# A change to a kernel

A Trainium2 kernel in raw Bass. Each change is traced through the code before it is run; then its result is given, and at the end why.

## The inputs

From the reference program:

~~~python
D_MODEL = 1024
BATCH = 1
SEQ = 256
DEPTH = 2
DEC_BATCH = 8
DEC_SEQ = 4
PAST_LEN = 2048
PAGE_SIZE = 128
RET_HEADS = 8
RET_DK = 64
RET_DV = 128
GLA_HEADS = 4
GLA_DK = 128
GLA_DV = 256
GLA_GATE_RANK = 16
GLA_GATE_NORM = 16.0
RWKV_HEADS = 16
RWKV_HD = 64
RWKV_W = RWKV_HEADS * RWKV_HD
RWKV_DECAY_RANK = 64
RWKV_A_RANK = 64
RWKV_GATE_RANK = 128
RWKV_GN_EPS = 64e-5
D_FF = 2816
N_EXPERTS = 8
TOP_K = 2
N_BRANCH = 3
CHUNK = 64
ROPE_BASE = 10000.0
EPS = 1e-6
RET_PROJ = 2 * RET_HEADS * RET_DK + 2 * RET_HEADS * RET_DV
GLA_PROJ = 2 * GLA_HEADS * GLA_DK + 2 * GLA_HEADS * GLA_DV + GLA_GATE_RANK
RWKV_PROJ = 3 * RWKV_W + RWKV_DECAY_RANK + RWKV_A_RANK + RWKV_GATE_RANK
MERGE_COLS = N_BRANCH * D_MODEL
IN_COLS = RET_PROJ + GLA_PROJ + RWKV_PROJ + MERGE_COLS
kernel_name = 'hybrid_retention_rwkv7_gla_decoder_step'
~~~

The reference program's inputs, by name, type and shape:

~~~text
x_prompt: float32 [1, 256, 1024]
x_sample: float32 [8, 4, 1024]
state_ret: float32 [2, 8, 8, 64, 128]
state_gla: float32 [2, 8, 4, 128, 256]
state_rwkv: float32 [2, 8, 16, 64, 64]
state_shift: float32 [2, 8, 3328]
norm_mix: float32 [2, 1024]
norm_ffn: float32 [2, 1024]
w_in: float32 [2, 1024, 12560]
gla_gk_up: float32 [2, 16, 512]
gla_gk_bias: float32 [2, 512]
gla_norm_w: float32 [2, 256]
rwkv_mu: float32 [2, 3328]
rwkv_w0: float32 [2, 1024]
rwkv_w_up: float32 [2, 64, 1024]
rwkv_a0: float32 [2, 1024]
rwkv_a_up: float32 [2, 64, 1024]
rwkv_g_up: float32 [2, 128, 1024]
rwkv_kk_scale: float32 [2, 1024]
rwkv_ka: float32 [2, 1024]
rwkv_rk: float32 [2, 16, 64]
rwkv_ln_w: float32 [2, 1024]
rwkv_ln_b: float32 [2, 1024]
w_branch: float32 [2, 3, 1024, 1024]
w_out: float32 [2, 1024, 1024]
ffn_w1: float32 [1, 1024, 2816]
ffn_w3: float32 [1, 1024, 2816]
ffn_w2: float32 [1, 2816, 1024]
moe_router: float32 [1, 1024, 8]
moe_w1: float32 [1, 8, 1024, 2816]
moe_w3: float32 [1, 8, 1024, 2816]
moe_w2: float32 [1, 8, 2816, 1024]
norm_final: float32 [1024]
~~~

## The kernel

This version passes the check below. Parts that the changes do not touch are left out, as marked.

~~~python
from contextlib import ExitStack, contextmanager
import numpy as np
import concourse.bass as bass
from concourse import mybir
F32 = mybir.dt.float32
U32 = mybir.dt.uint32
U8 = mybir.dt.uint8
ALU = mybir.AluOpType
ACT = mybir.ActivationFunctionType
D = 1024
DEPTH = 2
NP = 256
NB, NT = 8, 4
NS = NB * NT
T = NP + NS
TILE = 128
PAST = 2048
KT = D // 128
RET_H, RET_DK, RET_DV = 8, 64, 128
GLA_H, GLA_DK, GLA_DV, GLA_RANK = 4, 128, 256, 16
RW_H, RW_HD = 16, 64
RW_COLS = 3328
NLORA = 2
RW_SLABS = RW_COLS // 128
FF = 2816
FT = FF // 128
NE = 8
# ... lines 28 to 31 left out
EPS = 1e-6
GN_EPS = 64e-5
KAPPA = float(np.exp(-0.5))
RING = 8
SIDE_BEGUN = 6
WORK = 16032
# ... lines 38 to 51 left out
    return sum(g for g, n in STREAM[:p] if place < n)
UP_SLABS = 2 * FT
DOWN_SLABS = 24
HALF = T // 2
PAIRS_UP, PAIRS_DOWN = KT // 2, FT // 2
FF_SLABS = UP_SLABS + DOWN_SLABS
V_MIX, V_FFN, V_GKB, V_GNW, V_MU, V_W0, V_A0, V_KKS, V_KA, V_RK, V_LNW, V_LNB, NV = (
# ... lines 59 to 61 left out
GT = NS // 2
UP = NP + GT + CH
LEVELS64 = LEVELS[:-1]
def constants():
# ... lines 66 to 70 left out
    c["eps"] = np.tile(np.array([EPS, 1e-12, GN_EPS, 0.0]), (128, 1))
# ... lines 72 to 114 left out
    off, at = 0, {}
    for k, v in c.items():
        at[k] = (off, v.shape[1])
# ... lines 118 to 127 left out
    first, first_x, second = m[0][rows, :CH], m[0].T[rows, :CH], m[1][rows, :CH]
    m += [x[rows, :CH] for x in m[:len(LEVELS64)]] + [x.T[rows, :CH] for x in m[:len(LEVELS64)]]
    m += [first_x, first_x, first_x & sample, (first & sample)[:, :GT], (second & sample)[:, :GT]]
    row, tok = rows[:, None], np.arange(GT)[None, :]
# ... lines 132 to 147 left out
        sig = Signals(nc, name)
        with nc.Block() as block:
            yield block, sig
def rep(ap, axis, n):
    shape = list(ap.shape)
    return ap.unsqueeze(axis).to_broadcast(shape[:axis] + [n] + shape[axis:])
def wide(ap, n):
    return ap.to_broadcast(list(ap.shape[:-1]) + [n])
def build(nc, xT_in, w_mix, w_lora, w_rank, w_gkup, vec_in, vecf_in, router_in, w_ff, s_ret, s_gla, s_rw,
# ... lines 157 to 159 left out
    xT = sb("xT", [128, KT, T])
    hT = sb("hT", [128, KT, T])
    merged = sb("merged", [128, KT, T])
    proj = sb("proj", [128, 24, T])
    y_ret = sb("y_ret", [128, KT, T])
    y_gla = sb("y_gla", [128, KT, T])
    ring = sb("ring", [128, RING, KT, 128])
    lora_w = sb("lora_w", [128, KT, 272])
    gkup = sb("gkup", [16, 512])
    vec = sb("vec", [128, NV])
# ... lines 170 to 175 left out
    work = sb("work", [128, WORK])
    psum = nc.alloc_psum_tensor("psum", [128, 8 * 512], F32)
    bank = [psum[:, 512 * i:512 * i + 512] for i in range(8)]
# ... lines 179 to 181 left out
    ident, ones, headones, eye64 = cst("ident"), cst("ones"), cst("headones"), cst("eye64")
    headmean = cst("headmean")
    eps, tiny, gn_eps = (cst("eps")[:, i:i + 1] for i in range(3))
# ... lines 185 to 196 left out
    def settle(eng):
        eng.sem_inc(settled, 1)
    def grant(eng, *sems, by=1):
        for sem in sems:
            eng.sem_inc(sem, by)
    class Work:
        def __init__(self, region=None):
            self.at, self.region = 0, work[:, :] if region is None else region
        def __call__(self, *dims):
            n = int(np.prod(dims))
            assert self.at + n <= self.region.shape[1], (self.at, n)
            ap = self.region[:, self.at:self.at + n]
            self.at += n
            if len(dims) == 1:
                return ap
            names = [f"d{i}" for i in range(len(dims))]
            return ap.rearrange(f"p ({' '.join(names)}) -> p {' '.join(names)}", **dict(zip(names, dims)))
# ... lines 214 to 222 left out
    class Between:
# ... lines 224 to 235 left out
        def __call__(self, n, narrow=False):
            self.narrow = narrow
            for _ in range(n):
                next(self.products, None)
    settled = nc.alloc_semaphore(name="settled")
# ... lines 241 to 246 stand in the diff
            w = Work()
            self.cum, self.shin, self.shout = w(4, T), w(RW_SLABS, NB), w(RW_SLABS, 1 + NB)
            self.end = w.at
    slab_in = [nc.alloc_semaphore(name=f"slab_in{s}") for s in range(RING)]
    slab_done = nc.alloc_semaphore(name="slab_done")
    rank_in = [nc.alloc_semaphore(name=f"rank_in{s}") for s in range(2)]
    wr = lora_w[:, :, :].rearrange("p k n -> p (k n)")[:, 0:512].rearrange("p (s n) -> p s n", s=2)
    def rw_slab(n):
        if n in RW_ORDER[0]:
            return merged[:, 2 + RW_ORDER[0].index(n), :]
# ... lines 257 to 267 left out
    def load_first_group(sp, p, start=0):
        before = STREAM[p - 1][1] if p else 0
# ... lines 270 to 282 left out
    def load_ff_slab(sp, e, j, s, done, n=KT):
# ... lines 284 to 296 left out
    FIRST, MIDDLE, LAST_TWO = bank[0:6:3], bank[1:6:3], bank[2:6:3]
    def flat(ap):
        return ap.rearrange("p n t -> p (n t)")
    def sum_tiles(region, n, blocks):
        return (region[:, i, 0:128 * blocks].rearrange("p (k m) -> p k m", m=128) for i in range(n))
    def block_group(out, weights, x, ready=lambda k: None):
        for k in range(PAIRS_UP):
# ... lines 304 to 310 stand in the diff
        block_group(x[:, 2 * HALF:3 * HALF], a1[:, 0:4], h[:, 0:4, 0:HALF], lambda k: ready(k))
        block_group(x[:, 0:HALF], a1[:, 4:8], h[:, 4:8, 0:HALF], lambda k: ready(k + 4))
        pe.wait_ge(sig("wsum"), 4 * q + 3)
# ... lines 314 to 319 stand in the diff
        block_group(y[:, HALF:2 * HALF], s3, t3).then_inc(sig("middle_ps"), 1)
        pe.wait_ge(sig("wsum"), 4 * q + 4)
        block_group(z[:, 0:HALF], s4, h[:, 4:8, HALF:T])
        block_group(z[:, HALF:2 * HALF], a2[:, 4:8], t4).then_inc(slab_done, 2)
    def weight_sums(eng, op, sig, n, sums, blocks):
        (a11, a12), (a21, a22) = blocks
        s1, s2, s3, s4 = sums
        op.tensor_tensor(s1, a21, a22, ALU.add).then_inc(sig("wsum"), 1)
        op.tensor_tensor(s3, a11, a21, ALU.subtract).then_inc(sig("wsum"), 1)
        eng.wait_ge(sig("wsum"), 4 * n + 1)
        op.tensor_tensor(s2, s1, a11, ALU.subtract).then_inc(sig("wsum"), 1)
        eng.wait_ge(sig("wsum"), 4 * n + 3)
        op.tensor_tensor(s4, a12, s2, ALU.subtract).then_inc(sig("wsum"), 1)
    def activation_sums(dve, sig, n, out, lo, hi):
        t1, t2, t3, t4 = (out[:, i] for i in range(4))
        b11, b12, b21, b22 = lo[:, :, 0:HALF], lo[:, :, HALF:T], hi[:, :, 0:HALF], hi[:, :, HALF:T]
        nc.vector.tensor_tensor(t1, b12, b11, ALU.subtract).then_inc(sig("xsum"), 1)
        dve.wait_ge(sig("xsum"), n + 1)
        nc.vector.tensor_tensor(t2, b22, t1, ALU.subtract).then_inc(sig("xsum"), 1)
        nc.vector.tensor_tensor(t3, b22, b12, ALU.subtract).then_inc(sig("xsum"), 1)
        dve.wait_ge(sig("xsum"), n + 2)
        nc.vector.tensor_tensor(t4, b21, t2, ALU.subtract).then_inc(sig("xsum"), 1)
    def combine(dve, sig, q, done, c, first):
        two = lambda b: b[:, 0:2 * HALF].rearrange("p (n t) -> p n t", n=2)
        dve.wait_ge(sig("first"), q + 1)
        nc.vector.tensor_tensor(c[:, 0:5:4, :], two(FIRST[q % 2]), rep(first, 1, 2), ALU.add).then_inc(sig("u2"), 1)
        dve.wait_ge(sig("u2"), q + 1)
        dve.wait_ge(sig("middle_ps"), q + 1)
        nc.vector.tensor_tensor(c[:, 5:7, :], two(MIDDLE[q % 2]), rep(c[:, 4, :], 1, 2), ALU.add).then_inc(sig("u34"), 1)
        dve.wait_ge(sig("u34"), q + 1)
# ... lines 350 to 355 stand in the diff
        nc.scalar.activation(tail[:, :, 1:], ps[:, SAMPLE].rearrange("p (b t) -> p b t", t=NT), ACT.Copy)
        nc.scalar.activation(tail[:, :, 0:1], kept.shin[:, slab, :].unsqueeze(2), ACT.Copy)
        nc.scalar.activation(kept.shout[:, slab, 0:1], ps[:, NP - 1:NP], ACT.Copy)
        return nc.scalar.activation(kept.shout[:, slab, 1:1 + NB], ps[:, NP + NT - 1:T:NT], ACT.Copy)
    def mix_row(dve, sig, n, row, step, mu, out):
        nc.vector.tensor_tensor(step[:, 0:ROW - 1], row[:, 0:ROW - 1], row[:, 1:ROW],
                                ALU.subtract).then_inc(sig("step"), 1)
        dve.wait_ge(sig("step"), n + 1)
        nc.vector.scalar_tensor_tensor(out=out[:, 0:NP], in0=step[:, 0:NP], scalar=mu,
                                       in1=row[:, 1:1 + NP], op0=ALU.mult, op1=ALU.add)
        tail = slice(1 + NP, ROW)
        nc.vector.scalar_tensor_tensor(
# ... lines 368 to 370 left out
            op0=ALU.mult, op1=ALU.add).then_inc(sig("mixed"), 1)
# ... lines 372 to 374 left out
    def retention(nc, block, sig, layer, projected):
        w = Work()
        w.at = Kept().end
# ... lines 378 to 386 left out
        o, osq, lnv, rs = w(2, T), w(2, T), w(2, T), w(2, T)
# ... lines 388 to 393 left out
        PAIRS = RET_H // 2
        @block.sync
        def _(sp):
            def pair(i, load_next):
                sp.wait_ge(sig("stored"), i * 32 + 32)
                sp.dma_start(st, s_ret[layer, i]).then_inc(sig("state"), 16)
                sp.wait_ge(sig("fin"), i + 1)
                sp.dma_start(ret_p[layer, i], fin).then_inc(sig("stored"), 16)
                sp.wait_ge(sig("stS"), i * 2 + 2)
                sp.dma_start(ret_s[layer, i], st).then_inc(sig("stored"), 16)
                load_next()
# ... lines 405 to 408 left out
            sp.wait_ge(sig("stored"), PAIRS * 32 + 32)
        @block.tensor
        def _(pe):
            pe.wait_ge(projected("evacuated"), 4)
            pe.wait_ge(projected("taken"), 11)
# ... lines 414 to 490 left out
        def _(act):
            grant(act, sig("evac"), by=2)
            with act.Fori(0, PAIRS) as i:
                def evacuate(j):
                    act.wait_ge(slab_done, i * 6 + (slabs_before(layer, S_GLA) + j + 1))
                    settle(act)
                    nc.scalar.activation(proj[:, slabs_of_head(i)[j], :], B[6 + j % 2][:, 0:T],
                                         ACT.Silu if j >= 4 else ACT.Copy,
                                         scale=1.0 if j else GLA_DK ** -0.5).then_inc(sig("evac"), 1)
# ... lines 500 to 523 left out
                nc.scalar.activation(rs, lnv, ACT.Exp, scale=-0.5).then_inc(sig("rs"), 1)
# ... lines 525 to 528 left out
        def _(dve):
            grant(dve, sig("y"))
            with dve.Fori(0, PAIRS) as i:
# ... lines 532 to 568 left out
                dve.wait_ge(sig("rs"), i + 1)
                nc.vector.tensor_tensor(c1, o, rs, ALU.mult).then_inc(sig("on"), 1)
# ... lines 571 to 574 left out
    def gated_linear(nc, block, sig, layer, retained):
        w = Work()
        kept = Kept()
        w.at, cum = kept.end, kept.cum
# ... lines 579 to 586 left out
        o, osq, lnv, rs = w(2, T), w(2, T), w(T), w(T)
        row, step = w(2, ROW), w(2, ROW)
# ... lines 589 to 605 left out
        def _(sp):
# ... lines 607 to 628 left out
            sp.wait_ge(sig("row"), RW_SLABS)
            sp.dma_start(shift_out[layer], kept.shout).then_inc(sig("stored"), 16)
            sp.wait_ge(sig("stored"), GLA_H * 32 + 16)
        @block.tensor
        def _(pe):
            mm, transpose = nc.tensor.matmul, nc.tensor.transpose
            rw = Between([(lambda n=n: (pe.wait_ge(sig("row"), n + 1), slab_arrived(pe, S_RW, n // 6, n % 6)),
# ... lines 636 to 725 left out
            pe.wait_ge(sig("row"), GLA_H * 6 + 1)
# ... lines 727 to 800 left out
        def _(dve):
            tt, stt, pred = nc.vector.tensor_tensor, nc.vector.scalar_tensor_tensor, nc.vector.copy_predicated
# ... lines 803 to 915 left out
    def rwkv(nc, block, sig, layer):
# ... lines 917 to 932 left out
        MT, Sm, Qe, S = w(3, CH), w(3, CH), w(3, CH), w(4, CH)
# ... lines 934 to 938 left out
        o, oc, osq, lnv, rs = w(T), w(T), w(T), w(T), w(T)
# ... lines 940 to 965 left out
        def window(g, first=0):
# ... lines 967 to 1280 left out
        def _(act):
            cp = ACT.Copy
            def ac(out, in_, func, **kw):
                return nc.scalar.activation(out, in_, func, **kw)
            def sigmoids(i):
# ... lines 1286 to 1291 left out
                ac(a, LORA_A[:, 0:T], ACT.Sigmoid, bias=vec[:, V_A0 + i:V_A0 + i + 1]).then_inc(sig("sw"), 1)
# ... lines 1293 to 1300 left out
            def key_scale(i):
                nc.scalar.preload_act_table_set("natural_log_exp_and_others")
                act.wait_ge(sig("kk_ps"), i + 1)
                ac(lnk, P1[:, 0:T], ACT.Ln, bias=tiny).then_inc(sig("lnk"), 1)
                act.wait_ge(sig("lnk"), i + 1)
                ac(rsk, lnk, ACT.Exp, scale=-0.5).then_inc(sig("rsk"), 1)
            def decays(i):
# ... lines 1308 to 1310 left out
                ac(e_ex, dex, ACT.Exp, scale=-KAPPA).then_inc(sig("e"), 1)
                ac(eend, dend, ACT.Exp, scale=-KAPPA).then_inc(sig("eend"), 1)
# ... lines 1313 to 1316 left out
                ac(d[:, 4:], cum[:, NP + NT - 1:T:NT], ACT.Exp, scale=-KAPPA).then_inc(sig("ec"), 1)
# ... lines 1318 to 1338 left out
            def squares(i):
                act.wait_ge(sig("oc"), i + 1)
                ac(osq, oc, ACT.Square).then_inc(sig("osq"), 1)
            def rstd(i):
                act.wait_ge(sig("var_ps"), i + 1)
                ac(lnv, E[:, 0:T], ACT.Ln, bias=gn_eps).then_inc(sig("lnv"), 1)
                act.wait_ge(sig("lnv"), i + 1)
                ac(rs, lnv, ACT.Exp, scale=-0.5).then_inc(sig("rs"), 1)
# ... lines 1347 to 1382 left out
        def _(dve):
            tt, stt, ts = nc.vector.tensor_tensor, nc.vector.scalar_tensor_tensor, nc.vector.tensor_scalar
# ... lines 1385 to 1432 left out
            def decayed_states(i):
# ... lines 1434 to 1439 left out
                tt(dgm, rep(eye64, 1, 3), wide(edec[i % 2][:, 1:4].unsqueeze(2), CH), ALU.mult).then_inc(sig("dgm"), 1)
# ... lines 1441 to 1445 left out
            def clear_inverse(i):
                copy(X, rep(eye64, 1, 6))
                copy(XT, rep(eye64, 1, 6)).then_inc(sig("eye"), 1)
            def start_inverse(i):
                dve.wait_ge(sig("X_init_ps"), i + 1)
                dve.wait_ge(sig("eye"), i + 1)
                pred(by_head(X), rep(first_mask, 2, 2), SCORES2[:, :, 0:3 * CH].rearrange("p h (c s) -> p c h s", c=3)).then_inc(sig("X"), 1)
                pred(Po, rep(sample_mask[3], 1, 2), SCORES2[:, :, 3 * CH + GT:3 * CH + 2 * GT]).then_inc(sig("Po"), 1)
# ... lines 1454 to 1456 left out
                pred(Po, rep(sample_mask[4], 1, 2), SCORES2[:, :, 3 * CH + 3 * GT:4 * CH]).then_inc(sig("Ps"), 1)
                dve.wait_ge(sig("A_ps"), i + 1)
                pred(by_head(XT[:, 0:4]), rep(rep(mask64(1), 1, 2), 1, 2), score_units(0, 0)).then_inc(sig("XT"), 1)
            def mask_scores(i):
                tt(by_head(bPb[:, :, 1]), score_units(0, 1), rep(rep(cst("causal64"), 1, 2), 1, 2), ALU.mult)
                tt(PkPr.rearrange("p (c h) m s -> p c h (m s)", h=2),
                   SCORES[:, :, 2 * 128:4 * 128].rearrange("p h (c x) -> p c h x", c=2),
                   rep(rep(cst("strict_causal64"), 1, 2), 1, 2), ALU.mult).then_inc(sig("Pk"), 1)
            def level(i, n):
# ... lines 1466 to 1470 left out
                pred(XT[:, 0:4], rep(mask64(LEVELS64[n + 1]), 1, 4), u(W[:, NP:2 * NP], 4)).then_inc(sig("X"), 1)
# ... lines 1472 to 1475 left out
            def side_gate(i):
                dve.wait_ge(slab_done, i * 4 + (slabs_before(layer, S_SIDE) + 3))
                tt(merged[:, i, :], SIDE_BANK[0][:, 0:T], gate[:, 0, :], ALU.mult).then_inc(sig("side_used"), 1)
# ... lines 1479 to 1502 left out
            def final_state(i):
# ... lines 1504 to 1507 left out
                dve.sem_inc(sig("S"), 1)
# ... lines 1509 to 1515 left out
            def norm(i):
                dve.wait_ge(sig("rs"), i + 1)
# ... lines 1518 to 1528 left out
            copy(Po, rep(eye64[:, GT:2 * GT], 1, 2)).then_inc(sig("padded"), 1)
# ... lines 1530 to 1591 left out
    def mix_out(nc, block, sig, layer, delta):
        w = Work()
        gate, part, sq = w(4, T), w(2, T), w(2, T)
        lnv, rs = w(T), w(T)
        act1, hid = w(2, T), w(FT, T)
        wsum = w(2, 4, PAIRS_UP * 128)
        def down_sums(n):
            return wsum[:, n // 2 % 2].rearrange("p i m -> p (i m)")[:, 1024 * (n % 2):1024 * (n % 2) + 1024].rearrange(
                "p (i m) -> p i m", i=4)
        spare = Work(y_gla[:, :, :].rearrange("p k t -> p (k t)"))
        quad, first_product = spare(2, 7, HALF), spare(2, HALF)
        xsum_up = Work(y_ret[:, :, :].rearrange("p k t -> p (k t)"))(4, PAIRS_UP, HALF)
        xsum_down = Work(proj[:, :, :].rearrange("p k t -> p (k t)"))(4, PAIRS_DOWN, HALF)
        SUM, OUT, LG = bank[7], bank[4:7], bank[0]
        dense = layer == 0
        FF0 = slabs_before(layer, len(STREAM))
        @block.sync
        def _(sp):
            load_group(sp, S_RW_OUT, 1)
            load_first_group(sp, S_OUT)
            if dense:
# ... lines 1613 to 1623 stand in the diff
        @block.tensor
        def _(pe):
            def logits(k):
                if k == 0:
                    pe.wait_ge(sig("router"), 1)
                pe.wait_ge(sig("mixed"), k + 1)
                last = nc.tensor.matmul(LG[0:NE, 0:T], router[:, k, :], xT[:, k, :], start=(k == 0), stop=(k == KT - 1))
# ... lines 1631 to 1645 left out
            for s in range(RING):
                slab_arrived(pe, S_OUT, 0, s)
                if s >= 3:
                    pe.wait_ge(sig("mixed"), s - 2)
                for k in range(KT):
                    if s == 0:
                        pe.wait_ge(sig("merged"), k + 1)
# ... lines 1653 to 1657 left out
            pe.wait_ge(sig("summed"), KT - 1)
# ... lines 1659 to 1662 left out
            nc.tensor.matmul(SUM[:, 0:T], ones, sq[:, 1, :], start=False, stop=True).then_inc(sig("sum"), 1)
# ... lines 1664 to 1666 left out
            if dense:
                for f in range(FT):
                    for n in (2 * f, 2 * f + 1):
                        arrived(pe, n % RING, n // RING)
                    if f >= 2:
                        pe.wait_ge(sig("taken"), f - 1)
                    seven_products(pe, sig, f, ring[:, 2 * f % RING], ring[:, (2 * f + 1) % RING],
                                   sum_tiles(wsum[:, f % 2], 4, 4), xsum_up, hT,
                                   lambda k: f == 0 and pe.wait_ge(sig("normed"), k + 1))
                for n in range(DOWN_SLABS):
# ... lines 1677 to 1683 left out
                    if begin:
                        pe.wait_ge(sig("taken"), q - 1)
                    if n < 6:
                        pe.wait_ge(sig("product"), pairs[-1] + PAIRS_DOWN + 1)
                        pe.wait_ge(sig("xsum"), 4 * n + 8)
                    for k, p in enumerate(pairs):
# ... lines 1690 to 1692 left out
                        in_halves(x[:, 2 * HALF:3 * HALF], blocks[:, 0, k], lo[:, 0:HALF], opens, False)
                        in_halves(x[:, 0:HALF], blocks[:, 1, k], hi[:, 0:HALF], False, False)
                        if k == 0:
                            pe.wait_ge(sig("wsum"), 4 * (FT + n) + 3)
                        last = in_halves(x[:, HALF:2 * HALF], s2[:, k], t2, False, closes)
                        if closes:
                            last.then_inc(sig("first_ps"), 1)
                        in_halves(y[:, 0:HALF], s1[:, k], t1, opens, False)
                        last = in_halves(y[:, HALF:2 * HALF], s3[:, k], t3, False, closes)
                        if closes:
                            last.then_inc(sig("middle_ps"), 1)
                        if k == 0:
                            pe.wait_ge(sig("wsum"), 4 * (FT + n) + 4)
# ... lines 1706 to 1711 stand in the diff
            def square(n):
                act.wait_ge(sig("mixed"), n + 1)
                if n % KT >= 2:
                    act.wait_ge(sig("summed"), n - 1 - n // KT)
                ac(sq[:, n % 2, :], xT[:, n % KT, :], ACT.Square).then_inc(sig("square"), 1)
            for m in range(KT):
# ... lines 1718 to 1721 left out
                ps = bank[6 + n] if n < OUT_EARLY else bank[n % 4]
# ... lines 1723 to 1726 left out
            act.wait_ge(sig("sum"), 1)
            ac(lnv, SUM[:, 0:T], ACT.Ln, scale=1.0 / D, bias=eps).then_inc(sig("lnv"), 1)
            act.wait_ge(sig("lnv"), 1)
            ac(rs, lnv, ACT.Exp, scale=-0.5).then_inc(sig("rs"), 1)
            if dense:
                for q in range(FT + KT // 2):
# ... lines 1733 to 1735 left out
                    ac(first_product[:, q % 2, :], FIRST[q % 2][:, 2 * HALF:3 * HALF], ACT.Copy).then_inc(sig("first"), 1)
                    if q < FT:
                        act.wait_ge(sig("outer"), q + 1)
                        if q >= 2:
                            act.wait_ge(sig("product"), q - 1)
                        ac(act1[:, q % 2, :], quad[:, q % 2, 0:2, :].rearrange("p n t -> p (n t)"),
                           ACT.Silu).then_inc(sig("silu"), 1)
# ... lines 1743 to 1748 stand in the diff
            def add_slab(n, src):
                tt(xT[:, n % KT, :], xT[:, n % KT, :], src, ALU.add).then_inc(sig("mixed"), 1)
            def add_square(n):
                dve.wait_ge(sig("square"), n + 1)
                if n % KT == 0:
                    nc.vector.tensor_copy(sqacc, sq[:, n % 2, :]).then_inc(sig("summed"), 1)
                else:
                    dve.wait_ge(sig("summed"), n - n // KT)
                    tt(sqacc, sqacc, sq[:, n % 2, :], ALU.add).then_inc(sig("summed"), 1)
            if not dense:
                tt(router[:, :, :], router[:, :, :], wide(vec[:, V_FFN:V_FFN + KT].unsqueeze(2), NE),
                   ALU.mult).then_inc(sig("router"), 1)
            for m in range(KT):
# ... lines 1762 to 1764 left out
                tt(part[:, m % 2, :], bank[n % 4][:, 0:T], gate[:, m % 4, :], ALU.mult).then_inc(sig("part"), 1)
                dve.wait_ge(sig("part"), m + 1)
                tt(merged[:, m, :], merged[:, m, :], part[:, m % 2, :], ALU.add).then_inc(sig("merged"), 1)
# ... lines 1768 to 1772 left out
            def up_weight_sums(f):
# ... lines 1774 to 1777 left out
                a1, a2 = ring[:, 2 * f % RING], ring[:, (2 * f + 1) % RING]
                weight_sums(dve, nc.vector, sig, f, sum_tiles(wsum[:, f % 2], 4, 4),
                            ((a1[:, 0:4], a1[:, 4:8]), (a2[:, 0:4], a2[:, 4:8])))
            def down_weight_sums(n):
                j = UP_SLABS + n
                arrived(dve, j % RING, j // RING)
                dve.wait_ge(slab_done, FF0 + UP_SLABS + (n - 3 if n >= 4 else n // 2 * 2 - 2))
                c = len(down_pairs(j))
                b = ring[:, j % RING, 0:4 * c, :].rearrange("p (b k) m -> p b k m", b=4)
                weight_sums(dve, nc.vector, sig, FT + n, sum_tiles(down_sums(n), 4, c), ((b[:, 0], b[:, 1]), (b[:, 2], b[:, 3])))
            def add_pair(q):
                c = quad[:, (FT + q) % 2]
                combine(dve, sig, FT + q, FF0 + UP_SLABS + 6 * q + 6, c, first_product[:, (FT + q) % 2, :])
# ... lines 1791 to 1796 stand in the diff
            if dense:
                up_weight_sums(0)
                dve.wait_ge(sig("rs"), 1)
                for k in range(KT):
                    stt(out=hT[:, k, :], in0=xT[:, k, :], scalar=vec[:, V_FFN + k:V_FFN + k + 1], in1=rs, op0=ALU.mult,
                        op1=ALU.mult).then_inc(sig("normed"), 1)
                dve.wait_ge(sig("normed"), KT)
                activation_sums(dve, sig, 0, xsum_up, hT[:, 0:4, :], hT[:, 4:8, :])
                for f in range(FT):
                    if f + 1 < FT:
# ... lines 1807 to 1812 left out
                    dve.wait_ge(sig("taken"), f + 1)
# ... lines 1814 to 1816 left out
                    if done > 0 and (done % 2 == 0 or f == FT - 1):
                        n = (done - 1) // 2
                        pairs = down_pairs(UP_SLABS + n)
                        dve.wait_ge(sig("product"), f + 1)
                        activation_sums(dve, sig, 4 * n + 4, xsum_down[:, :, pairs[0]:pairs[-1] + 1, :],
                                        hid[:, pairs[0]:pairs[-1] + 1, :],
                                        hid[:, pairs[0] + PAIRS_DOWN:pairs[-1] + PAIRS_DOWN + 1, :])
                for n in range(2, DOWN_SLABS):
                    down_weight_sums(n)
                    if n % 6 == 2 and n > 6:
                        add_pair(n // 6 - 1)
                    if n % 6 == 4 and n > 6:
# ... lines 1829 to 1834 stand in the diff
        w.at = 10 * T
        htok, htok2 = w(2, D), w(2, 128)
        slot, base, gate2, weight = w(2, 3), w(2, 3), w(2, 3), w(3)
        lgn = w(T)
        lg, best, pick8 = w(3, NE), w(3, NE), w(3, NE).bitcast(U32)
# ... lines 1840 to 1842 left out
        total, npass, more, end, first = w(NE), w(NE), w(NE), w(NE), w(NE)
        before, ctlf = w(MAXP, NE), w(MAXP + 1)
# ... lines 1845 to 1849 left out
        lnv = w(T)
# ... lines 1851 to 1854 left out
        LG, LT, RANK = bank[0], bank[1], bank[0][:, 0:4 * NE]
        HG, SC, DOWN, SUM = bank[4:8], bank[1], bank[2:4], bank[0]
# ... lines 1857 to 1869 left out
        def _(sp):
# ... lines 1871 to 1876 left out
            def load_down(p, e, d):
                if d >= DRING:
                    sp.wait_ge(slab_done, count(p, FF_SLABS, FF0 + UP_SLABS + d - DRING + 1))
# ... lines 1880 to 1882 left out
                sp.dma_start(down_ring[:, d % DRING, 0:n], w_ff[e, UP_SLABS + d, :, 0:n]).then_inc(down_in[d % DRING], 16)
# ... lines 1884 to 1908 left out
            for k in range(0, KT, 2):
                sp.wait_ge(sig("normed"), k + 2)
                sp.dma_start(yT_out[:, k:k + 2, :], hT[:, k:k + 2, :]).then_inc(sig("stored"), 16)
# ... lines 1912 to 1918 left out
        def _(pe):
# ... lines 1920 to 1944 left out
            def ranks():
# ... lines 1946 to 1952 left out
                mm(RANK[:, 3 * NE:4 * NE], ones[0:NS], member[0:NS, 4, :], start=False, stop=True).then_inc(sig("rank"), 1)
# ... lines 1954 to 1971 left out
            def up(p, n, turn):
# ... lines 1973 to 1977 left out
                pe.wait_ge(sig("w3_free" if n % 2 else "w1_free"), turn * (RING // 2) + count(p, FT, n // 2 + 1))
# ... lines 1979 to 1981 left out
            def scatter_matrix(p):
                pe.wait_ge(sig("gated"), count(p, 1, 1))
                pe.wait_ge(sig("w3_free"), count(p, FT, FT + 1))
# ... lines 1985 to 2011 left out
            def expert(p):
# ... lines 2013 to 2023 left out
                pe.wait_ge(sig("w3_free"), count(p, FT, FT + 2))
# ... lines 2025 to 2032 left out
            def square_sum(k):
                pe.wait_ge(sig("square"), k + 1)
                last = mm(SUM[:, 0:T], ones, sq[:, k % 4, :], start=(k == 0), stop=(k == KT - 1))
                last.then_inc(sig("summed"), 1)
# ... lines 2037 to 2062 left out
        def _(act):
            ac, cp = nc.scalar.activation, ACT.Copy
            def silu(p, f):
# ... lines 2066 to 2068 left out
                act.wait_ge(sig("w3_free"), count(p, FT, f + 1))
                ac(act1[:, f % 2, :], bank[2 * f % 4][:, 0:CAP], ACT.Silu).then_inc(sig("w1_free"), 1)
            def take_down(p, m):
                act.wait_ge(slab_done, count(p, FF_SLABS, FF0 + UP_SLABS + 3 * m + 3))
# ... lines 2073 to 2092 left out
            def square(k):
                if k >= 4:
                    act.wait_ge(sig("summed"), k - 3)
                ac(sq[:, k % 4, :], xT[:, k, :], ACT.Square).then_inc(sig("square"), 1)
            grant(act, sig("w1_free"), sig("oT"), sig("otok"), by=2)
            for i in range(2):
# ... lines 2099 to 2101 left out
                if i == 0:
                    act.wait_ge(sig("dif"), 1)
                    ac(ex, ex, ACT.Exp).then_inc(sig("exp"), 1)
            act.wait_ge(sig("htok_ps"), 3)
            ac(htok2, bank[6][:, 0:256].rearrange("p (j n) -> p j n", j=2), cp).then_inc(sig("htok"), 1)
# ... lines 2107 to 2118 left out
            act.wait_ge(sig("summed"), KT)
            ac(lnv, SUM[:, 0:T], ACT.Ln, scale=1.0 / D, bias=eps).then_inc(sig("lnv"), 1)
            act.wait_ge(sig("lnv"), 1)
            ac(lgn, lnv, ACT.Exp, scale=-0.5).then_inc(sig("rs"), 1)
        @block.vector
        def _(dve):
            tt, ts, stt = nc.vector.tensor_tensor, nc.vector.tensor_scalar, nc.vector.scalar_tensor_tensor
# ... lines 2126 to 2131 left out
            def flat(x):
                return x.rearrange("p c i -> p (c i)")
# ... lines 2134 to 2138 left out
            dve.wait_ge(merge("rs"), 1)
            tt(lgn[0:NE], LG[0:NE, 0:T], rs[0:NE], ALU.mult).then_inc(sig("lgn"), 1)
# ... lines 2141 to 2189 left out
            then(nc.vector.tensor_tensor_scan(end, cst("ones")[:, 0:NE], npass, 0.0, ALU.mult, ALU.add))
# ... lines 2191 to 2205 left out
            def choose(p, f):
                if f == 2:
                    equal().then_inc(sig("pick"), 1)
                elif f == 3:
                    dve.wait_ge(sig("pick"), count(p, 5, 1))
                    tt(pick.rearrange("p c i n -> p (c i) n"), pick.rearrange("p c i n -> p (c i) n"),
                       column_of(flat(gate2), CAP), ALU.mult).then_inc(sig("pick"), 1)
# ... lines 2213 to 2228 left out
            def add_up(p, m):
                dve.wait_ge(sig("sc_ps"), count(p, KT, m + 1))
                k = (m - 2) % KT
                tt(xT[:, k, :], xT[:, k, :], ADD[m % 2][:, 0:T], ALU.add).then_inc(sig("added"), 1)
            def expert(p):
                for f in range(FT):
# ... lines 2235 to 2237 left out
                    dve.wait_ge(sig("w1_free"), count(p, FT, f + 3))
# ... lines 2239 to 2250 left out
            for m in range(2):
                dve.wait_ge(sig("sc_ps"), LAST + (m + 1))
                settle(dve)
                tt(xT[:, KT - 2 + m, :], xT[:, KT - 2 + m, :], ADD[m][:, 0:T], ALU.add).then_inc(sig("added"), 1)
            dve.wait_ge(sig("rs"), 1)
            for k in range(KT):
                stt(out=hT[:, k, :], in0=xT[:, k, :], scalar=vecf[:, k:k + 1], in1=lgn, op0=ALU.mult,
                    op1=ALU.mult).then_inc(sig("normed"), 1)
    def project_in(nc, block, sig, layer):
        kept = Kept()
        w = Work()
        w.at = kept.end
        lnv, rs = w(T), w(T)
        z, neg, la = w(4, T), w(4, T), w(4, T)
        gk = w(T)
        row, step = w(2, ROW), w(2, ROW)
        sq = w(2, T)
        w.at = 8090
# ... lines 2269 to 2277 stand in the diff
            for n in (2 * p, 2 * p + 1):
                slab_arrived(eng, S_RET, n // RING, n % RING)
        @block.sync
        def _(sp):
            if first:
                sp.dma_start(table[:, 0:FRONT], table_in[:, 0:FRONT]).then_inc(sig("front"), 16)
                for k in range(0, KT, 2):
                    sp.dma_start(xT[:, k:k + 2, :], xT_in[:, k:k + 2, :]).then_inc(sig(f"x{k}"), 16)
                sp.dma_start(vec[:, :], vec_in[0]).then_inc(sig("vec"), 16)
                sp.dma_start(lora_w[:, :, :], w_lora[0]).then_inc(sig("lora_w"), 16)
                sp.dma_start(gkup[:, :], w_gkup[0]).then_inc(sig("gkup"), 16)
                load_first_group(sp, S_RET)
                sp.dma_start(table[:, FRONT:], table_in[:, FRONT:]).then_inc(sig("table"), 16)
            sp.dma_start(kept.shin, s_shift[layer]).then_inc(sig("shift"), 16)
            if first:
# ... lines 2293 to 2297 left out
            load_first_group(sp, S_GLA)
            if first:
                sp.wait_ge(sig("small"), 32)
        @block.tensor
        def _(pe):
# ... lines 2303 to 2337 stand in the diff
            def take_first(p):
                act.wait_ge(sig("first_ps"), p + 1)
                if p >= 2:
                    act.wait_ge(sig("u2"), p - 1)
                ac(first_product[:, p % 2, :], FIRST[p % 2][:, 2 * HALF:3 * HALF], cp).then_inc(sig("first"), 1)
            def evacuate(p, func=cp):
                act.wait_ge(sig("taken"), p + 1)
                ac(flat(proj[:, 2 * p:2 * p + 2, :]), flat(quad[:, p % 2, 0:4, :]), func).then_inc(sig("evacuated"), 1)
            nc.scalar.preload_act_table_set("natural_log_exp_and_others")
            if first:
                for k in range(KT):
                    act.wait_ge(sig(f"x{k // 2 * 2}"), 16)
# ... lines 2350 to 2378 stand in the diff
            ac(lora[0:64, 0, :], lora[0:64, 0, :], ACT.Tanh)
            ac(lora[:, 1, :], lora[:, 1, :], ACT.Sigmoid)
            for p in range(2 * RING // 2, PAIRS):
                evacuate(p, ACT.Silu)
                if p + 1 < PAIRS:
                    take_first(p + 1)
            nc.scalar.preload_act_table_set("natural_log_exp_and_others")
        @block.vector
        def _(dve):
            tt, stt, ts = nc.vector.tensor_tensor, nc.vector.scalar_tensor_tensor, nc.vector.tensor_scalar
            def mix(s):
                dve.wait_ge(sig("row"), s + 1)
                mix_row(dve, sig, s, row[:, s], step[:, s], vec[:, V_MU + 24 + s:V_MU + 25 + s], lora[:, s, :])
            def pair_sums(p):
                pair_arrived(dve, p)
                if p >= 2:
                    dve.wait_ge(slab_done, slabs_before(layer, S_RET) + 2 * p - 2)
                a1, a2 = ring[:, 2 * p % RING], ring[:, (2 * p + 1) % RING]
                weight_sums(dve, nc.vector, sig, p, sum_tiles(wsum[:, p % 2], 4, 4),
                            ((a1[:, 0:4], a1[:, 4:8]), (a2[:, 0:4], a2[:, 4:8])))
            def pair(p):
                if p >= 2:
                    dve.wait_ge(sig("evacuated"), p - 1)
                combine(dve, sig, p, slabs_before(layer, S_RET) + 2 * p + 2, quad[:, p % 2], first_product[:, p % 2, :])
            nc.vector.memset(row[:, :, 0:1], 0.0).then_inc(sig("zero_col"), 1)
            if first:
                for k in range(KT):
# ... lines 2406 to 2443 stand in the diff
            for h in range(GLA_H):
                nc.vector.tensor_tensor_scan(kept.cum[:, h, :], cst("keep"), la[:, h, :], 0.0, ALU.mult, ALU.add)
# ... lines 2446 to 2452 stand in the diff
    for layer in range(DEPTH):
        with phase(nc, f"in{layer}") as (block, projected):
            project_in(nc, block, projected, layer)
            retained = Signals(nc, f"ret{layer}")
            retention(nc, block, retained, layer, projected)
            gated_linear(nc, block, Signals(nc, f"gla{layer}"), layer, retained)
        with phase(nc, f"rw{layer}") as (block, delta):
            rwkv(nc, block, delta, layer)
            merge = Signals(nc, f"mix{layer}")
            rs = mix_out(nc, block, merge, layer, delta)
            if layer > 0:
                experts(nc, block, Signals(nc, "moe"), layer, merge, rs)
def kernel(**inputs):
# ... lines 2466 to 2478 left out
    w_lora = np.empty((DEPTH, 128, KT, 272), np.float32)
    w_rank = np.empty((DEPTH, KT, 128, 256), np.float32)
    for l in range(DEPTH):
# ... lines 2482 to 2493 left out
        low = np.concatenate([parts[2][:, 3072:], w[:, o1 + 3072:o2]], 1)
        w_lora[l] = low.reshape(KT, 128, 272).transpose(1, 0, 2)
# ... lines 2496 to 2515 left out
    vec = np.concatenate([feat(a[k]) for k in ("norm_mix", "norm_ffn", "gla_gk_bias", "gla_norm_w")]
# ... lines 2517 to 2555 left out
~~~

## The check

Each version is built for the chip and then run in the instruction-level simulator with its race detector on. The run must end, and the outputs must be finite and agree with the reference within bounds. A version can fail by a data race, a semaphore race, a deadlock, NaN or inf, wrong values, a read of memory that it has not written, or a refusal by the build. The simulator fills memory that was never written with NaN and refuses most reads of bytes that still belong to an earlier tile.

## Change 1, to the kernel above

~~~diff
--- before.py
+++ after.py
@@ -241,6 +241,9 @@
     SAMPLE = slice(NP, T)
     masks32 = work[:, 12400:12400 + MASKS.shape[1]].bitcast(U32)
     sqacc = work[:, WORK - T:WORK]
+    unscaled, in_scale = merged, work[:, WORK - 2 * T:WORK - T]
+    xsum_in = Work(y_ret[:, :, :].rearrange("p k t -> p (k t)"))(4, PAIRS_UP, HALF)
+    GK_PS, LORA_PS, SUM_PS = bank[6], bank[1:3], bank[7]
     ROW = 1 + NP + (NT + 1) * NB
     class Kept:
         def __init__(self):
@@ -304,7 +307,7 @@
             ready(k)
             last = in_halves(out, weights[:, k], x[:, k], start=(k == 0), stop=(k == PAIRS_UP - 1))
         return last
-    def seven_products(pe, sig, q, a1, a2, sums, xsums, h, ready=lambda k: None):
+    def seven_products(pe, sig, q, a1, a2, sums, xsums, h, ready=lambda k: None, middle_free=lambda: None):
         s1, s2, s3, s4 = sums
         t1, t2, t3, t4 = (xsums[:, i] for i in range(4))
         x, y, z = FIRST[q % 2], MIDDLE[q % 2], LAST_TWO[q % 2]
@@ -314,6 +317,7 @@
         if q == 0:
             pe.wait_ge(sig("xsum"), 2)
         block_group(x[:, HALF:2 * HALF], s2, t2).then_inc(sig("first_ps"), 1)
+        middle_free()
         block_group(y[:, 0:HALF], s1, t1)
         if q == 0:
             pe.wait_ge(sig("xsum"), 4)
@@ -350,6 +354,31 @@
         dve.wait_ge(slab_done, done)
         nc.vector.tensor_tensor(c[:, 1:3, :], two(LAST_TWO[q % 2]), c[:, 5:7, :], ALU.add).then_inc(sig("outer"), 1)
         nc.vector.tensor_tensor(c[:, 3, :], MIDDLE[q % 2][:, 0:HALF], c[:, 6, :], ALU.add).then_inc(sig("taken"), 1)
+    def low_rank_products(pe, sig, squares, after):
+        for k in range(KT):
+            pe.wait_ge(sig("unscaled"), k + 1)
+            ends = dict(start=(k == 0), stop=(k == KT - 1))
+            nc.tensor.matmul(GK_PS[0:GLA_RANK, 0:T], lora_w[:, k, 256:272], unscaled[:, k, :], **ends)
+            for s in range(NLORA):
+                last = nc.tensor.matmul(LORA_PS[s][:, 0:T], lora_w[:, k, 128 * s:128 * s + 128], unscaled[:, k, :], **ends)
+            if k == KT - 1:
+                last.then_inc(sig("low_ps"), 1)
+            if k == after:
+                pe.wait_ge(sig(squares[0]), squares[1])
+                nc.tensor.matmul(SUM_PS[:, 0:T], ones, sqacc, start=True, stop=True).then_inc(sig("in_sum"), 1)
+    def input_scale(act, sig, lnv):
+        act.wait_ge(sig("in_sum"), 1)
+        nc.scalar.activation(lnv, SUM_PS[:, 0:T], ACT.Ln, scale=1.0 / D, bias=eps).then_inc(sig("in_lnv"), 1)
+        act.wait_ge(sig("in_lnv"), 1)
+        nc.scalar.activation(in_scale, lnv, ACT.Exp, scale=-0.5).then_inc(sig("in_rs"), 1)
+    def weigh(k):
+        return nc.vector.tensor_scalar(unscaled[:, k, :], xT[:, k, :], vec[:, V_MIX + k:V_MIX + k + 1], None, ALU.mult)
+    def scale_input(dve, sig, sums_before):
+        dve.wait_ge(sig("in_rs"), 1)
+        dve.wait_ge(sig("unscaled"), KT)
+        nc.vector.tensor_tensor(hT[:, :, :], unscaled[:, :, :], rep(in_scale, 1, KT), ALU.mult).then_inc(sig("scaled"), 1)
+        dve.wait_ge(sig("scaled"), 1)
+        activation_sums(dve, sig, sums_before, xsum_in, hT[:, 0:4, :], hT[:, 4:8, :])
     def fill_row(row, kept, slab, r, ps):
         tail = row[:, r, 1 + NP:ROW].rearrange("p (b t) -> p b t", t=NT + 1)
         nc.scalar.activation(row[:, r, 1:1 + NP], ps[:, 0:NP], ACT.Copy)
@@ -1613,11 +1642,11 @@
                 for j in range(FF_SLABS):
                     load_ff_slab(sp, 0, j, j % RING, FF0 + j - RING + 1, dense_slab_width(j))
                 sp.wait_ge(sig("normed"), KT)
-                sp.dma_start(vec[:, :], vec_in[layer + 1]).then_inc(sig("next"), 16)
-                sp.dma_start(lora_w[:, :, :], w_lora[layer + 1]).then_inc(sig("next"), 16)
-                sp.dma_start(gkup[:, :], w_gkup[layer + 1]).then_inc(sig("next"), 16)
+                sp.dma_start(vec[:, :], vec_in[layer + 1]).then_inc(sig("next_vec"), 16)
+                sp.dma_start(lora_w[:, :, :], w_lora[layer + 1]).then_inc(sig("next_low"), 16)
+                sp.dma_start(gkup[:, :], w_gkup[layer + 1]).then_inc(sig("next_up"), 16)
                 load_next_layer(sp)
-                sp.wait_ge(sig("next"), 3 * 16)
+                sp.wait_ge(sig("next_up"), 16)
             else:
                 for j in range(RING):
                     load_ff_slab(sp, 1, j, j, FF0 + j - RING + 1)
@@ -1706,6 +1735,9 @@
                         in_halves(z[:, 0:HALF], s4[:, k], hi[:, HALF:T], opens, False)
                         last = in_halves(z[:, HALF:2 * HALF], blocks[:, 3, k], t4, False, closes)
                     last.then_inc(slab_done, 1)
+                pe.wait_ge(sig("taken"), FT + 3)
+                pe.wait_ge(sig("next_low"), 16)
+                low_rank_products(pe, sig, ("summed", 2 * KT), KT - 2)
         @block.scalar
         def _(act):
             ac = nc.scalar.activation
@@ -1743,6 +1775,7 @@
                     else:
                         for m in range(2 * (q - FT), 2 * (q - FT) + 2):
                             square(KT + m)
+                input_scale(act, sig, lnv)
         @block.vector
         def _(dve):
             tt, stt = nc.vector.tensor_tensor, nc.vector.scalar_tensor_tensor
@@ -1791,6 +1824,11 @@
                 dve.wait_ge(sig("taken"), FT + q + 1)
                 for r in range(2):
                     add_slab(KT + 2 * q + r, flat(c[:, 2 * r:2 * r + 2, :]))
+                if q == 0:
+                    dve.wait_ge(sig("next_vec"), 16)
+                for k in range(2 * q, 2 * q + 2):
+                    dve.wait_ge(sig("mixed"), KT + k + 1)
+                    weigh(k).then_inc(sig("unscaled"), 1)
             def add_squares(q):
                 for m in range(2 * q, 2 * q + 2):
                     add_square(KT + m)
@@ -1829,6 +1867,7 @@
                         add_squares(n // 6 - 1)
                 add_pair(KT // 2 - 1)
                 add_squares(KT // 2 - 1)
+                scale_input(dve, sig, 4 * (1 + (PAIRS_DOWN + 1) // 2))
         return rs
     def experts(nc, block, sig, layer, merge, rs):
         w = Work()
@@ -2269,9 +2308,8 @@
         wsum = w(2, 4, PAIRS_UP * 128)
         spare = Work(flat(y_gla[:, :, :]))
         quad, first_product = spare(2, 7, HALF), spare(2, HALF)
-        xsum = Work(flat(y_ret[:, :, :]))(4, PAIRS_UP, HALF)
-        SUM, GK, LORA = bank[7], bank[4], bank[5:7]
-        Z = bank[4:8]
+        low = w(NLORA, T)
+        Z = bank[6], bank[7], bank[6], bank[7]
         first = layer == 0
         PAIRS = 3 * RING // 2
         def pair_arrived(eng, p):
@@ -2303,35 +2341,28 @@
             mm = nc.tensor.matmul
             if first:
                 pe.wait_ge(sig("front"), 16)
-            pe.wait_ge(sig("squares"), KT)
-            mm(SUM[:, 0:T], ones, sqacc, start=True, stop=True).then_inc(sig("sum"), 1)
-            if first:
                 pe.wait_ge(sig("lora_w"), 16)
-            for k in range(KT):
-                pe.wait_ge(sig("normed"), k + 1)
-                last = mm(GK[0:GLA_RANK, 0:T], lora_w[:, k, 256:272], hT[:, k, :], start=(k == 0), stop=(k == KT - 1))
-            last.then_inc(sig("gk_ps"), 1)
-            for s in range(NLORA):
-                for k in range(KT):
-                    last = mm(LORA[s][:, 0:T], lora_w[:, k, 128 * s:128 * s + 128], hT[:, k, :],
-                              start=(k == 0), stop=(k == KT - 1))
-                last.then_inc(sig("lora_ps"), 1)
+                low_rank_products(pe, sig, ("added_square", KT), 0)
+            def z_products(hs):
+                for h in hs:
+                    last = mm(Z[h][:, 0:T], gkup[:, 128 * h:128 * h + 128], gk[0:GLA_RANK, :], start=True, stop=True)
+                last.then_inc(sig("z_ps"), 1)
             for p in range(PAIRS):
                 pair_arrived(pe, p)
-                if p == 1:
-                    pe.wait_ge(sig("z"), 1)
                 if p >= 2:
                     pe.wait_ge(sig("taken"), p - 1)
                 seven_products(pe, sig, p, ring[:, 2 * p % RING], ring[:, (2 * p + 1) % RING],
-                               sum_tiles(wsum[:, p % 2], 4, 4), xsum, hT)
+                               sum_tiles(wsum[:, p % 2], 4, 4), xsum_in, hT,
+                               lambda k: p == 0 and first and pe.wait_ge(sig("scaled"), 1),
+                               lambda: p == 0 and pe.wait_ge(sig("low"), NLORA))
                 if p == 0:
                     pe.wait_ge(sig("gk"), 1)
-                    pe.wait_ge(sig("row"), NLORA)
                     if first:
                         pe.wait_ge(sig("gkup"), 16)
-                    for h in range(GLA_H):
-                        last = mm(Z[h][:, 0:T], gkup[:, 128 * h:128 * h + 128], gk[0:GLA_RANK, :], start=True, stop=True)
-                    last.then_inc(sig("z_ps"), 1)
+                    z_products((0, 1))
+                if p == 1:
+                    pe.wait_ge(sig("z"), 1)
+                    z_products((2, 3))
         @block.scalar
         def _(act):
             ac, cp = nc.scalar.activation, ACT.Copy
@@ -2350,29 +2381,31 @@
                     if k >= 2:
                         act.wait_ge(sig("added_square"), k - 1)
                     ac(sq[:, k % 2, :], xT[:, k, :], ACT.Square).then_inc(sig("square"), 1)
-            act.wait_ge(sig("sum"), 1)
-            ac(lnv, SUM[:, 0:T], ACT.Ln, scale=1.0 / D, bias=eps).then_inc(sig("lnv"), 1)
-            act.wait_ge(sig("lnv"), 1)
-            ac(rs, lnv, ACT.Exp, scale=-0.5).then_inc(sig("rs"), 1)
-            act.wait_ge(sig("gk_ps"), 1)
-            ac(gk[0:GLA_RANK], GK[0:GLA_RANK, 0:T], cp).then_inc(sig("gk"), 1)
+                input_scale(act, sig, lnv)
             act.wait_ge(sig("shift"), 16)
             act.wait_ge(sig("zero_col"), 1)
             for s in range(NLORA):
-                act.wait_ge(sig("lora_ps"), s + 1)
-                fill_row(row, kept, 24 + s, s, LORA[s]).then_inc(sig("row"), 1)
+                act.wait_ge(sig("low"), s + 1)
+                fill_row(row, kept, 24 + s, s, low[:, s, :]).then_inc(sig("row"), 1)
+            def take_z(n):
+                act.wait_ge(sig("z_ps"), n + 1)
+                for h in range(2 * n, 2 * n + 2):
+                    last = ac(z[:, h, :], Z[h][:, 0:T], ACT.Identity, bias=vec[:, V_GKB + h:V_GKB + h + 1])
+                last.then_inc(sig("z"), 1)
             take_first(0)
-            act.wait_ge(sig("z_ps"), 1)
-            for h in range(GLA_H):
-                last = ac(z[:, h, :], Z[h][:, 0:T], ACT.Identity, bias=vec[:, V_GKB + h:V_GKB + h + 1])
-            last.then_inc(sig("z"), 1)
+            take_z(0)
             evacuate(0)
             take_first(1)
+            take_z(1)
+            evacuate(1)
+            take_first(2)
             act.wait_ge(sig("neg"), 1)
             ac(neg, neg, ACT.Exp).then_inc(sig("ez"), 1)
+            evacuate(2)
+            take_first(3)
             act.wait_ge(sig("ez"), 1)
             ac(neg, neg, ACT.Ln, bias=1.0).then_inc(sig("lnz"), 1)
-            for p in range(1, 2 * RING // 2):
+            for p in range(3, 2 * RING // 2):
                 evacuate(p)
                 take_first(p + 1)
             act.wait_ge(sig("mixed"), NLORA)
@@ -2406,38 +2439,40 @@
                     dve.wait_ge(sig("square"), k + 1)
                     if k == 0:
                         nc.vector.tensor_copy(sqacc, sq[:, 0, :]).then_inc(sig("added_square"), 1)
+                        dve.wait_ge(sig("vec"), 16)
                     else:
                         dve.wait_ge(sig("added_square"), k)
                         tt(sqacc, sqacc, sq[:, k % 2, :], ALU.add).then_inc(sig("added_square"), 1)
-                    dve.wait_ge(sig("added_square"), k + 1)
-                    dve.sem_inc(sig("squares"), 1)
-                dve.wait_ge(sig("vec"), 16)
+                    dve.wait_ge(sig(f"x{k // 2 * 2}"), 16)
+                    weigh(k).then_inc(sig("unscaled"), 1)
+                scale_input(dve, sig, 0)
             else:
-                dve.sem_inc(sig("squares"), KT)
-            dve.wait_ge(sig("rs"), 1)
-            for k in range(KT):
-                stt(out=hT[:, k, :], in0=xT[:, k, :], scalar=vec[:, V_MIX + k:V_MIX + k + 1], in1=rs, op0=ALU.mult,
-                    op1=ALU.mult).then_inc(sig("normed"), 1)
-            dve.wait_ge(sig("normed"), KT)
-            activation_sums(dve, sig, 0, xsum, hT[:, 0:4, :], hT[:, 4:8, :])
+                dve.sem_inc(sig("xsum"), 4)
             pair_sums(0)
+            if first:
+                dve.wait_ge(sig("low_ps"), 1)
+            tt(gk[0:GLA_RANK], GK_PS[0:GLA_RANK, 0:T], in_scale[0:GLA_RANK], ALU.mult).then_inc(sig("gk"), 1)
+            for s in range(NLORA):
+                tt(low[:, s, :], LORA_PS[s][:, 0:T], in_scale, ALU.mult).then_inc(sig("low"), 1)
             for s in range(NLORA):
                 mix(s)
             pair_sums(1)
             pair(0)
             pair_sums(2)
-            dve.wait_ge(sig("z"), 1)
+            pair(1)
+            pair_sums(3)
+            dve.wait_ge(sig("z"), 2)
             stt(out=neg, in0=z, scalar=-1.0, in1=z, op0=ALU.mult, op1=ALU.min).then_inc(sig("neg"), 1)
             ts(la, z, 0.0, None, ALU.min).then_inc(sig("minz"), 1)
-            pair(1)
-            pair_sums(3)
+            pair(2)
+            pair_sums(4)
             dve.wait_ge(sig("minz"), 1)
             dve.wait_ge(sig("lnz"), 1)
             tt(la, la, neg, ALU.subtract).then_inc(sig("ls"), 1)
             dve.wait_ge(sig("ls"), 1)
             ts(la, la, 1.0 / 16.0, None, ALU.mult).then_inc(sig("la"), 1)
-            pair(2)
-            pair_sums(4)
+            pair(3)
+            pair_sums(5)
             dve.wait_ge(sig("la"), 1)
             if first:
                 dve.wait_ge(sig("table"), 16)
@@ -2446,7 +2481,7 @@
             if first:
                 dve.wait_ge(sig("masks"), 16)
                 nc.vector.tensor_copy(masks[:, :], masks32)
-            for p in range(3, PAIRS):
+            for p in range(4, PAIRS):
                 pair(p)
                 if p + 2 < PAIRS:
                     pair_sums(p + 2)
~~~

### Trace

1. Hunks in order.
   - Globals: `unscaled` aliases `merged`, `in_scale` is the slice of `work` below `sqacc`, `xsum_in` is on `y_ret`, and `GK_PS`, `LORA_PS`, `SUM_PS` are banks 6, 1-2 and 7.
   - `seven_products` gains a `middle_free` hook.
   - New helpers: `low_rank_products`, `input_scale`, `weigh`, `scale_input`.
   - Layer 0 `mix_out` sync: `next` is split into `next_vec`, `next_low`, `next_up`. PE, ACT and DVE tails run the next layer's norm and low-rank work there.
   - `project_in`: a new tile `low = w(NLORA, T)` follows `wsum`. `Z` shrinks to banks 6 and 7, used twice.
   - `project_in` PE, ACT and DVE are reordered around `low`, `gk`, `z` and the pairs.

2. PSUM in `mix_out`. `FIRST` is banks 0, 3; `MIDDLE` is 1, 4; `LAST_TWO` is 2, 5. `low_rank_products` writes 1, 2, 6, 7 after `pe.wait_ge(sig("taken"), FT + 3)`. The combines are q = 0..25, and count 25 means q = 24 (even, banks 0-2) is fully read. q = 25 uses banks 3-5. No bank conflict here.

3. PSUM in `project_in`. `LORA_PS` in banks 1, 2 must be read before p = 0 opens `MIDDLE[0]`. `lambda: p == 0 and pe.wait_ge(sig("low"), NLORA)` stands just before the write to `y`, and `z` (bank 2) follows on the same PE queue. `z_products((0, 1))` writes banks 6 and 7 after `gk`. That increment comes from the DVE read of bank 6, and it follows `in_scale`, which ACT made after reading bank 7. The second pair waits for `z` at 1. These close.

4. Deadlock in `in0`?
   - PE takes k = 0 at `unscaled` 1, then waits for `added_square` 8. ACT and DVE reach 8 without PE, so `in_sum`, `in_lnv` and `in_rs` follow.
   - DVE then computes `scaled` and the four sums, `pair_sums(0)`, waits for `low_ps`, and writes `gk` and `low`. PE passes `middle_free`.
   - ACT `take_z(0)` needs z_ps 1, after p = 0. `pair(0)` needs first 1. p = 1 uses `pair_sums(1)`, which precedes `pair(0)`.
   - `take_z(1)` needs z_ps 2, issued after p = 1. DVE waits for `z` 2 after `pair(1)` and `pair_sums(3)`, whose slab wait is met by pair 1's products.
   - ACT then does `take_first(2)` on p = 2 (sums made, taken 1), then `neg`. `pair(2)` and `pair(3)` find `first` 3 and 4 in turn. No cycle.

5. Layer 1 counts: `dve.sem_inc(sig("xsum"), 4)` satisfies PE's waits for 2 and 4, since the real sums were made in the previous phase. In `mix_out`, xsum before the last call is 4 × (1 + ⌈11/2⌉) = 28, the argument passed: 1 call for up and 6 for down. It agrees.

6. `merged` as `unscaled` in `mix_out`: `weigh(k)` runs after `mixed` KT+k+1, which follows the dense FF's products for output slab k. The out-projection matmuls that read `merged` precede the FF on PE, so it is ordered. `vec` is covered by `next_vec`, and `lora_w` by `next_low`.

7. `in_scale` space. T = 288 and WORK = 16032, so `in_scale` is 15456..15744 and `sqacc` 15744..16032. `mix_out`'s `w` ends at 34·288 + 4096 = 13888. No overlap there. Whether `masks32` reaches 15456 depends on `MASKS.shape[1]`, whose lines are left out.

8. Space of `low`. `w.at = 8090`, then `wsum = w(2, 4, PAIRS_UP * 128)`. PAIRS_UP = 4, so it takes 2·4·512 = 4096 columns and ends at 12186. `quad` and `first_product` come from `spare`, not `w`. So `low = w(NLORA, T)` is 12186..12762. `Work`'s assert only tests the end of the region (16032), so the build accepts it. But `masks32 = work[:, 12400:12400 + MASKS.shape[1]]`, and 12400 lies inside `low`, in slab s = 0 (12186..12474). Slab s = 1 (12474..12762) lies above 12400 entirely. Before this change nothing of `project_in` lay between 12186 and 12400, so the 12400 start was clear.

9. Is `masks32` live in `in0`? Yes: the last DVE part does `dve.wait_ge(sig("masks"), 16)` and `nc.vector.tensor_copy(masks[:, :], masks32)` under `if first`. The DMA that increments `masks` is not printed; it probably stands in the left-out lines after the `shift` load. Could it be ordered with `low`?
   - DVE writes `low` after waits for `low_ps`, `in_rs` and the like, none of which is `masks`. DVE's first printed wait for `masks` is near the end of its list.
   - So if the DMA goes first, the DVE write over its destination is unordered with it. ACT's `fill_row(..., low[:, s, :])` reads the same columns with only `low` waited for.
   - If instead the DMA were held until after `fill_row`, it would need a wait on `row` or later. No printed change adds one, and the old code had no use of those columns to wait for.

10. Consequence on values. If the masks land first, `low` overwrites mask columns 0 up to 362 (as many as `MASKS` has), and the later copy into `masks` takes floats. If they land later, `row` may take mask words as LoRA input. The Trainium skill's DMA page gives the completion semaphore as the only ordering with a DMA, so distance in the program closes nothing. Either way the accesses conflict, and the race detector meets them in layer 0 ahead of any output comparison.

11. Other new operands: `tt(low[:, s, :], LORA_PS[s][:, 0:T], in_scale, ...)` has one PSUM input, within the skill's limit for VectorE. `gk` on 16 partitions starts at 0 throughout. `fill_row` from SBUF `low` is legal for ScalarE. Nothing further.

12. Weighing: the handshakes and the bank reuse hold. The decisive fault is `low` at 12186..12762 lying over `masks32` at 12400, with no printed wait between the mask load and the `low` accesses. The forecast is a data race in `in0`. Wrong values would follow only if the hidden load happened to be ordered first, and a pass only if it is held behind `row`.

Verdict before the run: it fails with a data race (chance of passing: 7 in 100).

### Result

The version failed with a data race.

~~~text
RaceCondition: Single-core race (core 0)
WRITE(work) without proper synchronization with prior op WRITE(work) that updates in0_masks to 16, but this WRITE only waited on in0_masks >= 0. The prior op is SDMA packets on HWDGE queue of SP (qSPDynamicHW) engines 0,1,2,3,4,5,6,7,8,9,10,11,12,13,14,15 (#18 on engine 0).
Prior Instruction I-70 :  SP DMACopy out=[dt.uint32@work_set+12400:[[16032, 128], [1, 2064]]] in=[dt.uint32@masks_dram_set:[[2064, 128], [1, 2064]]] queue=qSPDynamicHW mode=Copy oob_is_err=True cce_op=AluOpType.bypass single_packet=False ant_dge_precooked=True  update:S[in0_masks]+=16
Current Instruction I-1082 : DVE TensorTensor out=[dt.float32@work_set+12186:[[16032, 128], [1, 288]]] in=[dt.float32@psum_set+512:[[4096, 128], [1, 288]], dt.float32@work_set+15456:[[16032, 128], [1, 288]]] op=AluOpType.mult  update:S[in0_low]++1
~~~

## Trying a fix

Step 8 found it: `low` at 12186 crosses `masks32` at 12400, whose 2064-column load updates `in0_masks` to 16 while DVE I-1082 waited on 0. `low` needs free, ordered space: `sq` suffices. Two printed waits in the layer 0 tail, `next_vec` and `summed`, also cannot be met.

~~~diff
--- before.py
+++ after.py
@@ -1642,6 +1642,7 @@
                 for j in range(FF_SLABS):
                     load_ff_slab(sp, 0, j, j % RING, FF0 + j - RING + 1, dense_slab_width(j))
-                sp.wait_ge(sig("normed"), KT)
-                sp.dma_start(vec[:, :], vec_in[layer + 1]).then_inc(sig("next_vec"), 16)
+                    if j == UP_SLABS:
+                        sp.wait_ge(sig("normed"), KT)
+                        sp.dma_start(vec[:, :], vec_in[layer + 1]).then_inc(sig("next_vec"), 16)
                 sp.dma_start(lora_w[:, :, :], w_lora[layer + 1]).then_inc(sig("next_low"), 16)
                 sp.dma_start(gkup[:, :], w_gkup[layer + 1]).then_inc(sig("next_up"), 16)
@@ -1738,5 +1739,5 @@
                 pe.wait_ge(sig("taken"), FT + 3)
                 pe.wait_ge(sig("next_low"), 16)
-                low_rank_products(pe, sig, ("summed", 2 * KT), KT - 2)
+                low_rank_products(pe, sig, ("summed", 2 * KT - 1), KT - 2)
         @block.scalar
         def _(act):
@@ -2309,5 +2310,5 @@
         spare = Work(flat(y_gla[:, :, :]))
         quad, first_product = spare(2, 7, HALF), spare(2, HALF)
-        low = w(NLORA, T)
+        low = sq
         Z = bank[6], bank[7], bank[6], bank[7]
         first = layer == 0
~~~

`low_ps` follows `added_square` 8, so `sq` is spent before `low`. DVE waits for `next_vec` in `add_pair(0)` at n = 8, but SP's last slab load needs n = 15 done; loading `vec` at slab 44 breaks that cycle. The first norm takes its last square straight from `sq`, so `summed` likely ends at 7 + 8 = 15. That count rests partly on left-out lines and, with hidden faults in `in1`, is the main risk. Chance of passing: 76 in 100.

The patched version passed the check.

The patched version passed in the simulator; it was not run on a chip. The patch cures the shared bytes: `low` on `sq` is ordered by `low_ps`. It gives up no part of the change. The run bears out the three edits together, none alone: no run showed the slab-load cycle or the `summed` count without its edit, and the count of 7 rests on left-out lines, as the forecast says.

## Why change 1 failed

Before this change the last tile after `w.at = 8090` was `wsum`, whose end at 12186 kept it clear of the mask load's destination. Nothing else protected those bytes, since DVE waits for `masks` only just before its copy.

The rule comes from the message and the Trainium skill's DMA page: only the full completion count says that a DMA's data has landed. On a chip, if the masks land first, `low` destroys 362 of their columns before the copy; if they land between the multiply and `fill_row`, mask words enter the row.

The trace in hindsight. Step 8 decided it, with step 9 giving the missing wait. The result settles step 7's doubt: the masks end at 14464, below 15456. The load's place in step 9 was a guess from left-out lines; the message, which has the DMA as the prior op, puts it before the write to `low`.

Step 12, "the handshakes and the bank reuse hold", does not stand for the handshakes. Neither point was run alone; the patched version mends both:
- PE waits for `summed` at 2·KT = 16. The first pass likely gives KT - 1 = 7 (the sum matmul takes `sq[:, 1, :]` separately) and the second 8, so 15.
- Step 6's "`vec` is covered by `next_vec`" misses that DVE waits for it at n = 8. SP issues it after slab 67, whose ring slot likely needs 60 slabs done; PE, lacking `wsum` for n = 9, stops at 53.

To carry over. When a tile is added to a bump allocator, add up its end against every fixed-offset view of the same buffer, such as `masks32`, because the allocator's assert tests only the region's end. Where they overlap, look for the waits that order the accesses: `mix_out`'s tiles end at 13888 and cross the same columns without harm, after the masks have been copied out. When a wait on a reused counter is added, recount its increments and what the waiting engine still owes the signaller.
